# A change to a kernel

A Trainium2 kernel in Tile. Each change is traced through the code before it is run; then its result is given, and at the end why.

## The inputs

From the reference program:

~~~python
D_MODEL = 1024
BATCH = 1
SEQ = 512
DEPTH = 2
GLA_HEADS = 4
GLA_DK = 64
GLA_DV = 128
GLA_RANK = 16
GLA_TAU = 16.0
GLA_CHUNK = 64
DIFF_HEADS = 4
DIFF_DH = 64
DIFF_DV = 2 * DIFF_DH
Q_BLOCK = 128
A_QK = GLA_HEADS * GLA_DK
A_V = GLA_HEADS * GLA_DV
B_QK = DIFF_HEADS * 2 * DIFF_DH
B_V = DIFF_HEADS * DIFF_DV
EVEN_IN = 2 * A_QK + 2 * A_V + GLA_RANK + 2 * B_QK + B_V
EVEN_MIX = A_V + B_V
DIL_PATTERNS = ((128, 1), (512, 4), (2048, 16))
DIL_GROUPS = 3
DIL_HEADS = 4
DIL_DH = 128
ODD_IN = DIL_GROUPS * 3 * DIL_HEADS * DIL_DH
ODD_MIX = DIL_HEADS * DIL_DH
D_FF = 2816
CONV_W = 3
EPS = 1e-6
N_EVEN = (DEPTH + 1) // 2
N_ODD = DEPTH // 2
kernel_name = "hybrid_gla_diffattn_dilated_convffn"
_drawn_inputs = setup_inputs
def setup_inputs(seed: int = 0) -> dict:
    key = jax.random.key(seed)
    ks = iter(jax.random.split(key, 32))
    nrm = lambda shape, scale: jax.random.normal(next(ks), shape, jnp.float32) * scale
    gain = lambda shape: 1.0 + nrm(shape, 0.02)
    return {
        "x": nrm((BATCH, SEQ, D_MODEL), 1.0),
        "norm_mix": gain((DEPTH, D_MODEL)),
        "norm_ffn": gain((DEPTH, D_MODEL)),
        "ev_w_in": nrm((N_EVEN, D_MODEL, EVEN_IN), D_MODEL ** -0.5),
        "ev_w_a2": nrm((N_EVEN, GLA_RANK, A_QK), GLA_RANK ** -0.5),
        "ev_b_a": nrm((N_EVEN, A_QK), 0.1),
        "ev_gla_gain": gain((N_EVEN, GLA_DV)),
        "ev_dq_gain": gain((N_EVEN, DIFF_DH)),
        "ev_dk_gain": gain((N_EVEN, DIFF_DH)),
        "ev_lq1": nrm((N_EVEN, DIFF_DH), 0.1),
        "ev_lk1": nrm((N_EVEN, DIFF_DH), 0.1),
        "ev_lq2": nrm((N_EVEN, DIFF_DH), 0.1),
        "ev_lk2": nrm((N_EVEN, DIFF_DH), 0.1),
        "ev_diff_gain": gain((N_EVEN, DIFF_DV)),
        "ev_w_out": nrm((N_EVEN, EVEN_MIX, D_MODEL), EVEN_MIX ** -0.5),
        "od_w_in": nrm((N_ODD, D_MODEL, ODD_IN), D_MODEL ** -0.5),
        "od_q_gain": gain((N_ODD, DIL_DH)),
        "od_k_gain": gain((N_ODD, DIL_DH)),
        "od_w_out": nrm((N_ODD, ODD_MIX, D_MODEL), ODD_MIX ** -0.5),
        "ffn_w_up": nrm((DEPTH, D_MODEL, 2 * D_FF), D_MODEL ** -0.5),
        "ffn_conv_w": nrm((DEPTH, CONV_W, 1, 2 * D_FF), CONV_W ** -0.5),
        "ffn_conv_b": nrm((DEPTH, 2 * D_FF), 0.01),
        "ffn_w_down": nrm((DEPTH, D_FF, D_MODEL), D_FF ** -0.5),
    }
def setup_inputs(seed=0):
    import zlib
    import numpy as np
    out = dict(_drawn_inputs(seed))
    spreads = {}
    factors = {'norm_ffn': 3.058,
     'ev_b_a': 3.018,
     'ev_gla_gain': 6.433,
     'ev_dq_gain': 4.656,
     'ev_dk_gain': 5.064,
     'ev_lq1': 6.298,
     'ev_lk1': 8.0,
     'ev_diff_gain': 4.884,
     'od_q_gain': 8.0,
     'od_k_gain': 8.0,
     'ffn_conv_b': 6.316,
     'ev_lq2': 8.0,
     'ev_lk2': 8.0}
    for name, (base, spread) in spreads.items():
        noise = np.random.default_rng([zlib.crc32(name.encode()), seed]).standard_normal(out[name].shape)
        drawn = base * np.exp(spread * noise) if base else spread * noise
        out[name] = __import__('jax').numpy.asarray(drawn.astype(out[name].dtype))
    for name, factor in factors.items():
        out[name] = (out[name] * factor).astype(out[name].dtype)
    return out
~~~

## The kernel

This version passes the check below. Parts that the changes do not touch are left out, as marked.

~~~python
import heapq
from contextlib import ExitStack
import numpy as np
import concourse.bass as bass
import concourse.tile as tile
from concourse import mybir
from concourse._compat import with_exitstack
F32 = mybir.dt.float32
F32R = mybir.dt.float32r
I32 = mybir.dt.int32
AF = mybir.ActivationFunctionType
ALU = mybir.AluOpType
AX = mybir.AxisListType
PSUM = bass.MemoryType.PSUM
P = 128
S = 512
D = 1024
DC = D // P
NT = S // P
DFF = 2816
NF = DFF // P
EPS = 1e-6
NEG = -1e30
C_ID, C_LT, C_SM = 0, P, 2 * P
C_KEEP = C_SM + 8
C_E0, C_E1, C_B, C_SU, C_W0, C_W1, C_W2, C_MC, C_MB, C_MC2, C_MD = (C_KEEP + i * P for i in range(11))
C_N = C_MD + P
def constants():
    i = np.arange(P)
    col, row = i[None, :], i[:, None]
    same = (row // 64) == (col // 64)
    c = np.zeros((P, C_N), np.float32)
    c[:, C_ID:C_ID + P] = np.eye(P)
    c[:, C_E0:C_E0 + P] = np.where((col < 64) & (row <= col), -1 / 16, 0)
    c[:, C_E1:C_E1 + P] = np.where(col < 64, np.where((row > col) & (row < 64), 1 / 16, 0),
                                   np.where((row >= 64) & (row <= col), -1 / 16, 0))
    c[:, C_B:C_B + P] = np.where(same & (row <= col), 1 / 16, 0)
    c[:, C_SU:C_SU + P] = np.where(row > col, 1 / 16, 0)
    c[:, C_MC:C_MC + P] = np.where(col > row, NEG, 0)
    trow, tcol = (4 * (v % 32) + v // 32 for v in (row, col))
    c[:, C_MC2:C_MC2 + P] = np.where(tcol > trow, NEG, 0)
    c[:, C_MB:C_MB + P] = np.where(tcol < trow, NEG, 0)
    c[:, C_MD:C_MD + P] = np.where((row % 4 == col % 4) & (col <= row), 0, NEG)
    c[:, C_LT:C_LT + P] = np.where(row <= col, 1, 0)
    c[:, C_SM + 0] = 1 / 16
    c[:, C_SM + 1] = np.where(i < 64, 1 / 16, 0)
    c[:, C_SM + 2] = np.where(i < 64, 1, 0)
    c[:, C_SM + 3] = np.where(i < 64, 0.125, 0)
    c[:, C_SM + 4] = np.where(i < 64, 0, 0.125)
    c[:, C_SM + 5] = 1.0
    c[:, C_SM + 6] = EPS
    return c
GROUPS = ((0, 8), (8, 8), (16, 6))
LEAD = 2
HOME = 64
def weight_slabs():
    slabs = []
    def tok(w, c0, n):
        nk = 2 if n == 512 else 4
        slabs.extend((w, 0, k * P, nk, c0, n) for k in range(0, DC, nk))
    def ffn(i):
        for gi, (f0, n) in enumerate(GROUPS):
            for j in range(f0 + (gi > 0), f0 + n + (gi < 2)):
                slabs.extend(("ffn_w_up", i, 0, DC, half + j * P, P) for half in (0, DFF))
            slabs.extend(("ffn_w_down", i, f0 * P, n, c * P, P) for c in range(DC))
    for c0, n in ((2576, 512), (1280, 272), (1552, 512), (2064, 512), (0, 512), (512, 512), (1024, 256)):
        tok("ev_w_in", c0, n)
    for r0 in (512, 0):
        slabs.extend(("ev_w_out", 0, r0, 4, c0, 256) for c0 in range(0, D, 256))
    ffn(0)
# ... lines 71 to 75 left out
def lay_out(a):
    def cols(v):
        return np.moveaxis(v.reshape(*v.shape[:-1], -1, P), -1, 0).reshape(P, -1)
    two = [np.tile(a[k], 2) for k in ("ev_dq_gain", "ev_dk_gain")]
# ... lines 80 to 92 left out
def trunk_kernel(ctx: ExitStack, tc: tile.TileContext, x, weights, params, lqks, w_a2, consts, out):
    nc = tc.nc
    V, A, G, T = nc.vector, nc.scalar, nc.gpsimd, nc.tensor
    per = ctx.enter_context(tc.tile_pool(name="per", bufs=1))
    wp = ctx.enter_context(tc.tile_pool(name="wp", bufs=2))
    sm = ctx.enter_context(tc.tile_pool(name="sm", bufs=4))
    tmp = ctx.enter_context(tc.tile_pool(name="tmp", bufs=2))
    ps = ctx.enter_context(tc.tile_pool(name="ps", bufs=8, space=PSUM))
    dr = ctx.enter_context(tc.tile_pool(name="dr", bufs=1, space=bass.MemoryType.DRAM))
    ctx.enter_context(tc.manual_schedule(engines={T.engine}))
    def bank():
        return ps.tile([P, 512], F32, name="bank")
    LN_EXP = "natural_log_exp_and_others"
    A.preload_act_table_set(LN_EXP)
    cst = per.tile([P, HOME * 5], F32, name="cst")[:, :C_KEEP]
    ident = cst[:, C_ID:C_ID + P]
    ones = cst[:, C_SM + 5:C_SM + 6]
    def con(c0, n=P):
        return cst[:, c0:c0 + n]
    SLAB = 1088
    slabs = []
    off = 0
    for _, _, _, a, _, b in weight_slabs():
# ... lines 116 to 118 left out
    def load_next():
        src, a, b = slabs[len(loaded)]
        n = a * b
        raw = wp.tile([P, SLAB], F32, name="raw", bufs=3)
        hi = wp.tile([P, SLAB], F32R, name="hi", bufs=3)
        lo = wp.tile([P, SLAB], F32R, name="lo", bufs=3)
        cut = n if loaded else n // 2
        for c0 in range(0, n, cut):
            c1 = min(n, c0 + cut)
            nc.sync.dma_start(raw[:, c0:c1], src[:, c0:c1])
            r = A.activation(hi[:, c0:c1], raw[:, c0:c1], AF.Copy)
            if not loaded:
                tc.keep_in_program_order(r)
            V.tensor_tensor(out=lo[:, c0:c1], in0=raw[:, c0:c1], in1=hi.bitcast(F32)[:, c0:c1], op=ALU.subtract)
        v = [t[:, :n].rearrange("p (a b) -> p a b", a=a) for t in (hi, lo)]
        loaded.append(v)
    used = [0]
    def slab():
        i = used[0]
        used[0] += 1
        while len(loaded) < min(i + 3, len(slabs)):
            load_next()
        return loaded[i]
    xT = per.tile([P, DC, S], F32, name="xT")
    hhi = per.tile([P, DC, S], F32R, name="hhi")
    hlo = per.tile([P, DC, S], F32R, name="hlo")
    def split(hi, lo, src, gain):
        if gain is None:
            A.activation(hi, src, AF.Copy)
            V.tensor_tensor(out=lo, in0=src, in1=hi.bitcast(F32), op=ALU.subtract)
        else:
            A.activation(hi, src, AF.Copy, scale=gain)
            V.scalar_tensor_tensor(out=lo, in0=src, scalar=gain, in1=hi.bitcast(F32), op0=ALU.mult, op1=ALU.subtract)
    def rsqrt(dst, ss, scale, work=None):
        shape = list(dst.shape)
        a, y, u = work or (sm.tile(shape, F32, name=f"rs_{x}{shape[1]}") for x in "ayu")
        V.tensor_scalar(a, ss, scale, EPS, ALU.mult, ALU.add)
        A.activation(y, a, AF.Ln)
        A.activation(y, y, AF.Exp, scale=-0.5)
        V.tensor_tensor(out=u, in0=y, in1=y, op=ALU.mult)
        V.scalar_tensor_tensor(out=u, in0=u, scalar=-0.5, in1=a, op0=ALU.mult, op1=ALU.mult)
        V.scalar_tensor_tensor(out=dst, in0=u, scalar=1.5, in1=y, op0=ALU.add, op1=ALU.mult)
    V.memset(hhi[:, DC - 1].bitcast(F32), 1.0)
    warm = bank()
    for _ in range(9):
        T.matmul(warm, hhi[:, DC - 1, :P], hhi[:, DC - 1], start=True, stop=True)
    onesr = per.tile([P, P], F32R, name="onesr")
    V.memset(onesr.bitcast(F32), 1.0)
    def to_h(c, gain):
        split(hhi[:, c], hlo[:, c], xT[:, c], gain[:, c:c + 1])
    sqacc = [None]
    def sumsq(c, first):
        if first:
            sqacc[0] = per.tile([P, S], F32, name="sqacc", tag="row", bufs=1)
            tc.keep_in_program_order(A.activation(sqacc[0], xT[:, c], AF.Square))
        else:
            sq = tmp.tile([P, S], F32, name="sq")
            A.activation(sq, xT[:, c], AF.Square)
            V.tensor_tensor(out=sqacc[0], in0=sqacc[0], in1=sq, op=ALU.add)
    class Rstd:
        def __init__(self):
            self.r, self.pb, self.i = None, None, 0
        def add(self, views):
            if self.i == 0:
                self.pb = bank()
            for v in views:
                T.matmul(self.pb[:, self.i:self.i + 1], v, ones, start=(self.i == 0), stop=(self.i == NT - 1))
                self.i += 1
            if self.i == NT:
                self.r = per.tile([P, NT], F32, name="rstd4", bufs=2)
                rsqrt(self.r, self.pb[:, :NT], 1.0 / D)
    def rstd_rows(hi, lo):
        pb = bank()
        split(hi, lo, sqacc[0], None)
        for i, v in enumerate((hi, lo)):
            T.matmul(pb, onesr, v, start=(i == 0), stop=(i == 1))
        bc = per.tile([P, S], F32, name="rstd_bc", tag="row", bufs=1)
        a, y, u = (tmp.tile([P, S], F32, name="qn", bufs=3) for _ in range(3))
        rsqrt(bc, pb, 1.0 / D, (a, y, u))
        return bc
    prm = per.tile([P, 38], F32, name="prm")
# ... lines 200 to 205 left out
    conv = per.tile([P, 2, 4, 2 * NF], F32, name="conv")
    lam = per.tile([P, 40], F32, name="lam")[:, 0:1]
    def masked(out, sc, mask, nm):
        V.tensor_tensor_reduce(out=out, in0=sc, in1=mask, scale=-1.0, scalar=3e38, op0=ALU.add, op1=ALU.min,
                               accum_out=nm)
    now = [0.0]
    events = []
    count = [0]
    def at(delay, fn, tag):
        count[0] += 1
        heapq.heappush(events, (now[0] + delay, count[0], tag, fn))
    def fire():
        while events and events[0][0] <= now[0]:
            heapq.heappop(events)[3]()
    def pe(us):
        now[0] += us
    def run(steps):
        for us in steps:
            pe(us)
            fire()
    def drain(tag):
        while any(e[2] == tag for e in events):
            e = heapq.heappop(events)
            now[0] = max(now[0], e[0])
            e[3]()
    PASS = 0.216 / 512
    def tok_gemm(n, lhs, evict, before=None, chunkwise=False):
        ps = [bank() for _ in range(NT)]
        nsl = 4 if n == 512 else 2
        kper = DC // nsl
        for s in range(nsl):
            whi, wlo = slab()
            if before is not None:
                before(s)
            by_chunk = chunkwise and s == 0
            for step in range(kper * NT // 2):
                for u in range(2):
                    k, t = divmod(2 * step + u, NT) if by_chunk else ((2 * step + u) % kper, (2 * step + u) // kper)
                    kc = s * kper + k
                    for j, (a, b) in enumerate(((hhi, whi), (hhi, wlo), (hlo, whi)) if by_chunk else
                                               ((hhi, whi), (hlo, whi), (hhi, wlo))):
                        T.matmul(ps[t][:, :n], lhs(a[:, kc], t), b[:, k, :n],
                                 start=(kc == 0 and j == 0), stop=(kc == DC - 1 and j == 2))
                    if s == nsl - 1 and k == kper - 1:
                        evict(t, ps[t])
                if by_chunk or (2 * step + 2) % kper == 0:
                    yield 3 * (2 if by_chunk else kper) * n * PASS
    def nat(v, t):
        return v[:, t * P:(t + 1) * P]
    def feat_gemm(nk, ncol, rhi, rlo, evict):
        whi, wlo = slab()
        for d in range(ncol // P):
            ps = bank()
            for k in range(nk):
                for j, (w, r) in enumerate(((whi, rhi), (wlo, rhi), (whi, rlo))):
                    T.matmul(ps, w[:, k, d * P:(d + 1) * P], r(k), start=(k == 0 and j == 0),
                             stop=(k == nk - 1 and j == 2))
            evict(d, ps)
            yield 3 * nk * 512 * PASS
    def add_x(d, ps):
        V.tensor_tensor(out=xT[:, d], in0=xT[:, d], in1=ps, op=ALU.add)
    def heads(v, n=4):
        return v.rearrange("p (h d) -> p h d", h=n)
    def norm_scale(src, nh, r=None):
        sq = tmp.tile([P, S], F32, name="sq")
# ... lines 271 to 274 left out
        ss = sm.tile([P, nh], F32, name=f"ss{nh}")
        V.tensor_reduce(out=ss, in_=heads(sq, nh), axis=AX.X, op=ALU.add)
        rr = sm.tile([P, nh], F32, name=f"rr{nh}")
# ... lines 278 to 281 left out
    def transposes(src):
        pt = bank()
        for h in range(4):
            T.transpose(pt[:, h * P:(h + 1) * P], src[:, h * P:(h + 1) * P], ident)
        pe(0.43)
        return heads(pt)
    def qk_evict(dst, gain, nh, r, tag, then=None, put=None):
        def f(t, ps):
            rr = norm_scale(ps, nh, r(t))
            qn = tmp.tile([P, S], F32, name="qn", bufs=3)
            V.tensor_tensor(out=heads(qn, nh), in0=heads(ps, nh),
                            in1=rr.unsqueeze(2).to_broadcast([P, nh, 512 // nh]), op=ALU.mult)
            def tr():
                pt = transposes(qn)
                to = dst[:, :, t * P:(t + 1) * P]
                if put is not None:
                    to, pt = put(dst, t), pt.rearrange("p h (t l) -> p h t l", t=NT)
                if gain is None:
                    A.activation(to, pt, AF.Copy)
                else:
                    A.activation(to, pt, AF.Copy, scale=gain)
                if then is not None:
                    then(t)
            at(6.5 + t, tr, tag)
        return f
    def scaled(dst, r, c0=0, n=512, then=None):
        def f(t, ps):
            A.activation(dst[:, t, c0:c0 + n], ps[:, :n], AF.Copy, scale=r(t))
            if then is not None:
                then(t)
        return f
    rs4 = Rstd()
    def r0(t):
        return rs4.r[:, t:t + 1]
    with tc.tile_pool(name="m0", bufs=1) as m0, tc.tile_pool(name="t0", bufs=2) as t0:
        def t8(name, dt=F32):
            return m0.tile([P, 4, 512], dt, name=name, tag="t8", bufs=8)
        def t2(shape, name):
            return t0.tile(shape, F32, name=name, tag="t2", bufs=9)
        wide = m0.tile([P, 4 * P], F32, name="wide")
        tri = m0.tile([P, 4, P], F32R, name="tri")
        lqk, tr4 = t2([P, 4, 64], "lqk"), t2([P, 4, P], "tr4")
        def load_params():
            L = nc.sync
            L.dma_start(cst, consts[:, :C_KEEP])
            L.dma_start(tr4, consts[:, C_E0:C_W0].rearrange("p (a b) -> p a b", a=4))
            L.dma_start(wide, consts[:, C_W0:C_MC + P])
            L.dma_start(lqk, lqks.to_broadcast([P, 4, 64]))
            L.dma_start(conv.rearrange("p i q c -> p (i q c)"), params[:, 38:])
        def prepare_params():
            V.tensor_scalar(prm[:, 34:35], prm[:, 34:35], prm[:, 35:36], float(P) ** -0.5, ALU.mult, ALU.mult)
            V.tensor_scalar(prm[:, 36:37], prm[:, 36:37], prm[:, 37:38], 0.125, ALU.mult, ALU.mult)
            V.tensor_scalar(prm[:, 33:34], prm[:, 33:34], 1.0 - (0.8 - 0.6), None, ALU.mult)
            V.tensor_copy(tri, tr4)
            lp = t2([P, 2, 64], "lp")
            le = t2([P, 2], "le")
            lv = lqk.rearrange("p (m q) d -> p m q d", q=2)
            V.tensor_tensor(out=lp, in0=lv[:, :, 0], in1=lv[:, :, 1], op=ALU.mult)
            V.tensor_reduce(out=le, in_=lp, axis=AX.X, op=ALU.add)
            A.activation(le, le, AF.Exp)
            V.tensor_scalar(lam, le[:, 0:1], le[:, 1:2], 0.8 - 0.6, ALU.subtract, ALU.add)
# ... lines 343 to 353 left out
        def before(s):
            if s < 3:
                for c in (2 * s + 2, 2 * s + 3):
                    to_h(c, gmix[0])
            for c in range(max(0, 2 * s - 2), 2 * s if s < 3 else DC):
                sumsq(c, c == 0)
            if s == 2:
                load_params()
                at(6.0, prepare_params, "params")
            if s == 3:
                at(2.0, lambda: rs4.add([nat(sqacc[0], t) for t in range(NT)]), "params")
        bv, qT, kT, aqk, ag, ohi, olo, av = (t8("bv"), t8("qT"), t8("kT"), t8("aqk"), t8("ag"), t8("ohi", F32R),
                                             t8("olo", F32R), t8("av"))
        wa2 = m0.tile([32, 256], F32, name="wa2")
        V.memset(wa2, 0.0)
        G.dma_start(wa2[0:17], w_a2)
        ar = m0.tile([P, NT, 32], F32, name="ar")
        V.memset(ar, 0.0)
        V.memset(ar[:, :, 16:17], 1.0)
        def head_norm(src, n, dst_hi, dst_lo, gain, gate, tag):
            rr = norm_scale(src, 4)
            if gate is not None:
                V.tensor_tensor(out=src, in0=src, in1=gate, op=ALU.mult)
            on = tmp.tile([P, S], F32, name="qn", bufs=3)
            V.tensor_tensor(out=heads(on), in0=heads(src), in1=rr.unsqueeze(2).to_broadcast([P, 4, P]), op=ALU.mult)
            def tr():
                split(dst_hi[:, :, n * P:(n + 1) * P], dst_lo[:, :, n * P:(n + 1) * P], transposes(on), gain)
            at(7.5, tr, tag)
        FILL = 1.2
        SLOPE = 0.55
        DTR = 5.5
        DPV = 2.5
        def diff_scores(i):
            n, h = divmod(i, 4)
            nk = (n + 1) * P
            pr, zs = [], []
            for m in range(2):
                sc = bank()
                rs = slice(64 * m, 64 * m + 64)
                T.matmul(sc[:, :nk], qT[rs, h, n * P:(n + 1) * P], kT[rs, h, :nk], start=True, stop=True)
                pe(4 * nk * PASS)
                nm = sm.tile([P, 16], F32, name="nm")[:, 0:1]
                p = t2([P, 512], f"p{m}")
                masked(p[:, :nk], sc[:, :nk], wide[:, 4 * P - nk:], nm)
                z = sm.tile([P, 1], F32, name=f"z{m}")
                A.activation(p[:, :nk], p[:, :nk], AF.Exp, bias=nm, scale=-1.0, accum_out=z)
                V.reciprocal(z, z)
                pr.append(p)
                zs.append(z)
            V.tensor_scalar(zs[1], zs[1], lam, None, ALU.mult)
            V.tensor_scalar(pr[1][:, :nk], pr[1][:, :nk], zs[1], None, ALU.mult)
            V.scalar_tensor_tensor(out=pr[0][:, :nk], in0=pr[0][:, :nk], scalar=zs[0], in1=pr[1][:, :nk],
                                   op0=ALU.mult, op1=ALU.subtract)
            at(DTR, lambda: diff_tr(n, h, pr[0]), "diff")
            if i < 15:
                at(FILL + SLOPE * (n + 1), lambda: diff_scores(i + 1), "diff")
        def diff_tr(n, h, w):
            nk = (n + 1) * P
            pt = bank()
            for j in range(n + 1):
                T.transpose(pt[:, j * P:(j + 1) * P], w[:, j * P:(j + 1) * P], ident)
            pe(0.107 * (n + 1))
            wT = t2([P, 512], "wT")
            A.activation(wT[:, :nk], pt[:, :nk], AF.Copy)
            at(DPV, lambda: diff_pv(n, h, wT), "diff")
        po = {}
        def diff_pv(n, h, wT):
# ... lines 421 to 426 left out
            if h == 3:
                o = t0.tile([P, 512], F32, name="o")
# ... lines 429 to 432 left out
        def after_k(t):
            if t == NT - 1:
                at(1.0, lambda: diff_scores(0), "diff")
        la = m0.tile([P, NT, 2, 256], F32R, name="la")
        dd = m0.tile([P, NT, 8], F32, name="dd")
        St = m0.tile([P, 4, P], F32, name="St")
        Ss = m0.tile([P, 4, P], F32, name="Ss")
        scl = m0.tile([P, 4], F32, name="scl")
        V.memset(scl, 1.0)
        ltm = con(C_LT).bitcast(I32)[:, None, :].to_broadcast([P, 4, P])
        def agr_evict(t, ps):
            A.activation(ar[:, t, 0:16], ps[:, 256:272], AF.Copy, scale=r0(t))
            scaled(ag, r0, 256, 256)(t, ps)
            at(1.0, lambda: decay1(t), "gla")
        def decay1(t):
            pt = bank()
            T.transpose(pt[:32, :P], ar[:, t], ident)
            pe(0.1)
            arT = t0.tile([32, P], F32, name="arT", bufs=1)
            V.tensor_copy(arT, pt[:32, :P])
            at(2.0, lambda: decay2(t, arT), "gla")
        def decay2(t, arT):
# ... lines 455 to 463 left out
            y2 = t2([P, 4, 2, 64], "y2")
            for u in range(2):
                V.scalar_tensor_tensor(out=y2[:, :, u], in0=heads(y), scalar=0.0, in1=heads(e), op0=ALU.min,
                                       op1=ALU.subtract)
            split(heads(la[:, t, 0]), heads(la[:, t, 1]), y2[:, :, 0], None)
            at(4.0, lambda: decay3(t, y2), "gla")
        def decay3(t, y2):
            pd = bank()
            for h in range(4):
                T.matmul(pd[:, 2 * h:2 * h + 2], y2[:, h], con(C_SM, 2), start=(h == 0), stop=(h == 3))
            pe(0.3)
            A.activation(dd[:, t], pd[:, :8], AF.Exp)
        GTICK = 6.0
        def gla_sums(n):
            pe_, pb = bank(), bank()
            for b, q0 in ((pe_, 0), (pb, 2)):
                for u in range(2):
                    for m in range(2):
                        T.matmul(b[:, u * 256:u * 256 + 256], tri[:, q0 + u], la[:, n, m], start=(u == 0 and m == 0),
                                 stop=(u == 1 and m == 1))
            pe(0.87)
            ee = t2([P, 2, 4, 64], "ee")
            eb = t2([P, 2, 4, 64], "eb")
            A.activation(ee.rearrange("p a h d -> p (a h d)"), pe_, AF.Exp)
            A.activation(eb.rearrange("p a h d -> p (a h d)"), pb, AF.Exp)
            q = heads(aqk[:, n, 0:256])
            k = heads(aqk[:, n, 256:512])
            ks = t2([P, 4, 2, 64], "ks")
            qs = t2([P, 4, 2, 64], "qs")
            V.scalar_tensor_tensor(out=ks[:, :, 0], in0=ee[:, 0], scalar=con(C_SM + 2, 1), in1=k, op0=ALU.mult,
                                   op1=ALU.mult)
            V.tensor_tensor(out=ks[:, :, 1], in0=ee[:, 1], in1=k, op=ALU.mult)
            for u in range(2):
                V.scalar_tensor_tensor(out=qs[:, :, u], in0=eb[:, 0], scalar=con(C_SM + 3 + u, 1), in1=q,
                                       op0=ALU.mult, op1=ALU.mult)
            kd = None
            if n < NT - 1:
                kd = t2([P, 4, 2, 64], "kd")
                for u in range(2):
                    V.tensor_tensor(out=kd[:, :, u], in0=eb[:, 1], in1=k, op=ALU.mult)
            at(5.0, lambda: gla_tr(n, ks, qs, kd), "gla")
            if n < NT - 1:
                at(GTICK, lambda: gla_sums(n + 1), "gla")
        def gla_tr(n, ks, qs, kd):
            ksT = t2([P, 4, P], "ksT")
            qsT = t2([P, 4, P], "qsT")
            A.activation(ksT, transposes(ks.rearrange("p h a d -> p (h a d)")), AF.Copy)
            V.tensor_copy(qsT, transposes(qs.rearrange("p h a d -> p (h a d)")))
            at(3.0, lambda: gla_att(n, ksT, qsT, kd), "gla")
        def gla_att(n, ksT, qsT, kd):
            pa = bank()
            for h in range(4):
                T.matmul(pa[:, h * P:(h + 1) * P], ksT[:, h], qsT[:, h], start=(h == 0), stop=(h == 3))
            pe(0.87)
            att = t2([P, 4, P], "att")
            G.memset(att, 0.0)
            V.copy_predicated(out=att, mask=ltm, data=heads(pa))
            when_landed(lambda: gla_out(n, att, qsT, kd))
        landed = []
        waiting = []
        def when_landed(fn):
            if len(landed) == 2:
                at(3.0, fn, "gla")
            else:
                waiting.append(fn)
        def landing(t):
            if t == NT - 1:
                landed.append(1)
                if len(landed) == 2:
                    for i, fn in enumerate(waiting):
                        at(1.0 + 3 * i, fn, "gla")
        def gla_out(n, att, qsT, kd):
            po = bank()
            for h in range(4):
                hs = slice(h * P, (h + 1) * P)
                T.matmul(po[:, hs], att[:, h], av[:, n, hs], start=(h == 0), stop=(h == 3 and n == 0))
                if n > 0:
                    T.matmul(po[:, hs], qsT[:, h], Ss[:, h], start=False, stop=(h == 3))
            pe(0.87 if n == 0 else 1.75)
            o = t0.tile([P, 512], F32, name="o")
            A.activation(o, po, AF.Copy)
            if n < NT - 1:
                V.tensor_copy(scl[64:128, :], dd[64:128, n + 1].rearrange("p (h u) -> p h u", u=2)[:, :, 1])
                pv = bank()
                for h in range(4):
                    hs = slice(h * P, (h + 1) * P)
                    T.matmul(pv[:, hs], kd[:, h], av[:, n, hs], start=(h == 0), stop=(h == 3))
                pe(1.6)
                pvv = heads(pv)
                if n == 0:
                    V.tensor_copy(St, pvv)
                else:
                    for h in range(4):
                        V.scalar_tensor_tensor(out=St[:, h], in0=St[:, h], scalar=dd[:, n, 2 * h:2 * h + 1],
                                               in1=pvv[:, h], op0=ALU.mult, op1=ALU.add)
                for h in range(4):
                    V.tensor_scalar(Ss[:, h], St[:, h], scl[:, h:h + 1], None, ALU.mult)
            head_norm(o, n, oahi, oalo, g_gla, ag[:, n], "gla")
        def agr1_evict(t, ps):
            scaled(ag, r0, 0, 256)(t, ps)
            if t == NT - 1:
                A.activation(ag.rearrange("p t d -> p (t d)"), ag.rearrange("p t d -> p (t d)"), AF.Silu)
                tc.keep_in_program_order(A.preload_act_table_set(LN_EXP))
            landing(t)
        def late(t, ps):
            at(8.0, lambda: scaled(bv, r0)(t, ps), "params")
        run(tok_gemm(512, nat, late, before, chunkwise=True))
        run(tok_gemm(272, nat, agr_evict))
        run(tok_gemm(512, nat, qk_evict(qT, g_dqk, 8, r0, "diff")))
        run(tok_gemm(512, nat, qk_evict(kT, None, 8, r0, "diff", after_k)))
        run(tok_gemm(512, nat, scaled(aqk, r0)))
        oahi, oalo = t8("oahi", F32R), t8("oalo", F32R)
        run(tok_gemm(512, nat, scaled(av, r0, then=landing)))
        run(tok_gemm(256, nat, agr1_evict))
        for half, (hi, lo) in enumerate(((ohi, olo), (oahi, oalo))):
            drain(("diff", "gla")[half])
            for c0 in range(0, DC, 2):
                def ev(d, ps, c0=c0, half=half):
                    add_x(c0 + d, ps)
                    if half == 1:
                        to_h(c0 + d, gffn[0])
                        sumsq(c0 + d, c0 + d == 0)
                run(feat_gemm(4, 256, lambda k: hi[:, k], lambda k: lo[:, k], ev))
    def ffn(i, done):
        with tc.tile_pool(name=f"f{i}", bufs=2) as fp:
            def up(j):
                whi, wlo = slab()
                ps = bank()
                for kc in range(DC):
                    for m, (w, r) in enumerate(((whi, hhi), (wlo, hhi), (whi, hlo))):
                        T.matmul(ps, w[:, kc], r[:, kc], start=(kc == 0 and m == 0),
                                 stop=(kc == DC - 1 and m == 2))
                pe(3 * DC * 512 * PASS)
                return ps
            def conv3(ps, j, name):
                u = fp.tile([P, S], F32, name="u" + name)
                c = fp.tile([P, S], F32, name="c" + name)
                V.tensor_tensor(out=u, in0=ps, in1=bc, op=ALU.mult)
                cw = [conv[:, i, q, j:j + 1] for q in range(4)]
                A.activation(c, u, AF.Identity, bias=cw[3], scale=cw[2])
                V.scalar_tensor_tensor(out=c[:, 1:], in0=u[:, :S - 1], scalar=cw[1], in1=c[:, 1:], op0=ALU.mult,
                                       op1=ALU.add)
                V.scalar_tensor_tensor(out=c[:, 2:], in0=u[:, :S - 2], scalar=cw[0], in1=c[:, 2:], op0=ALU.mult,
                                       op1=ALU.add)
                return c
            ghi, glo = {}, {}
            def gate(j, pg, pv):
                cg = conv3(pg, j, "g")
                cv = conv3(pv, NF + j, "v")
                silu = A.activation(cg, cg, AF.Silu)
                if j == NF - 1:
                    tc.keep_in_program_order(A.preload_act_table_set(LN_EXP))
                V.tensor_tensor(out=cv, in0=cg, in1=cv, op=ALU.mult)
                ghi[j] = fp.tile([P, S], F32R, name="ghi", bufs=10)
                glo[j] = fp.tile([P, S], F32R, name="glo", bufs=10)
                split(ghi[j], glo[j], cv, None)
            def chunk(j):
                pg = up(j)
                gate(j, pg, up(NF + j))
                fire()
            def down(gi):
                f0, n = GROUPS[gi]
                last = gi == len(GROUPS) - 1
                def part(c, w, ps, ks, ts=slice(0, S)):
                    for k in ks:
                        for m, (a, b) in enumerate(((w[0], ghi), (w[1], ghi), (w[0], glo))):
                            T.matmul(ps[:, ts], a[:, k], b[f0 + k][:, ts], start=(k == 0 and m == 0),
                                     stop=(k == n - 1 and m == 2))
                    pe(3 * len(ks) * (ts.stop - ts.start) * PASS)
                def end(c, ps, ts=slice(0, S)):
                    V.tensor_tensor(out=xT[:, c, ts], in0=xT[:, c, ts], in1=ps[:, ts], op=ALU.add)
                    if last:
                        done(c, ts)
# ... lines 637 to 654 left out
            bc = rstd_rows(*(fp.tile([P, S], F32R, name=f"sq{x}", bufs=1) for x in ("hi", "lo")))
# ... lines 656 to 662 left out
    def by_res(v):
        return v.rearrange("p (l r) -> p r l", r=4)
    def done0(c, ts):
        hi, lo = (v[:, c].rearrange("p (r l) -> p r l", r=4) for v in (hhi, hlo))
        split(hi, lo, by_res(xT[:, c]), gmix[1][:, c:c + 1])
        sumsq(c, c == 0)
    ffn(0, done0)
    rs1s = Rstd()
    def make_rs(s):
        if s in (1, 2):
            rs1s.add([by_res(sqacc[0])[:, t] for t in (2 * s - 2, 2 * s - 1)])
    def rs1(t):
        return rs1s.r[:, t:t + 1]
    with tc.tile_pool(name="m1", bufs=1) as m1:
        def t8(name, dt=F32):
            return m1.tile([P, 4, 512], dt, name=name, tag="t8", bufs=4)
        st0 = m1.tile([P, HOME], F32, name="st0")[:, :8 * NT].rearrange("p (t a h) -> p t a h", t=NT, a=2)
        st12 = m1.tile([P, NT, 2, 2, 4], F32, name="st12")
        st = [st0, st12[:, :, 0], st12[:, :, 1]]
        masks = m1.tile([P, 4, P], F32, name="masks")
        nc.sync.dma_start(masks, consts[:, C_MC:].rearrange("p (a b) -> p a b", a=4))
        PR = [m1.tile([P, 4, 7, P], F32, name="PR0")] + [m1.tile([P, 4, NT, P], F32, name=f"PR{g}") for g in (1, 2)]
        vts = [m1.tile([P, NT, 512], F32, name=f"vt{g}") for g in range(3)]
        fac = []
        def probs(dst, sc, g, t, h):
            nk = sc.shape[1]
            m = masks[:, 3 - nk // P:3].rearrange("p a b -> p (a b)") if g == 0 else masks[:, 3 * (g - 1)]
            nm = st[g][:, t, 0, h:h + 1]
            masked(dst, sc, m, nm)
            A.activation(dst, dst, AF.Exp, bias=nm, scale=-1.0, accum_out=st[g][:, t, 1, h:h + 1])
# ... lines 693 to 721 left out
        s0 = m1.tile([P, HOME], F32, name="s0")[:, :8 * NT].rearrange("p (t a h) -> p t a h", t=NT, a=2)
        f0 = m1.tile([P, HOME], F32, name="f0")[:, :NT * 4].rearrange("p (t h) -> p t h", t=NT)
        d0 = dr.tile([P, NT, 8], F32, name="d0")
        e0 = dr.tile([P, NT, 4], F32, name="e0")
        def residues():
            G.dma_start(d0, st0.rearrange("p t a h -> p t (a h)"))
            for t in range(NT):
                G.dma_start(s0[32 * t:32 * t + 32].rearrange("p r a h -> p r (a h)"),
                            d0.rearrange("(r l) t c -> t l r c", r=4)[t])
        def factors():
            sn = [s0, st[1], st[2]]
            mx = m1.tile([P, NT, 4], F32, name="mx")
            V.tensor_tensor(out=mx, in0=sn[0][:, :, 0], in1=sn[1][:, :, 0], op=ALU.min)
            V.tensor_tensor(out=mx, in0=mx, in1=sn[2][:, :, 0], op=ALU.min)
            eg = m1.tile([P, 3, NT, 4], F32, name="eg")
# ... lines 737 to 739 left out
            den = m1.tile([P, NT, 4], F32, name="den")
            dt = m1.tile([P, NT, 4], F32, name="dt")
# ... lines 742 to 754 left out
        def weigh(g, h):
# ... lines 756 to 759 left out
            def tr():
                for b0 in range(0, nb, 4):
                    n = min(4, nb - b0)
                    pt = bank()
                    for b in range(n):
                        T.transpose(pt[:, b * P:(b + 1) * P], PR[g][:, h, b0 + b], ident)
                    pe(0.107 * n)
                    A.activation(PR[g][:, h, b0:b0 + n].rearrange("p b k -> p (b k)"), pt[:, :n * P], AF.Copy)
            at(1.5, tr, "weigh")
        def pv(h):
            po = bank()
            n0 = po.rearrange("p (t l r) -> p t r l", t=NT, r=4)
            n12 = by_res(po)
            blocks = [(g, b) for g in range(3) for b in range(7 if g == 0 else 4)]
            for i, (g, b) in enumerate(blocks):
                t, kb = ((b + 1) // 2, b // 2) if g == 0 else (b, b)
                to, w = (n0[:, t], PR[g][:, h, b].rearrange("p (r l) -> p r l", r=4)) if g == 0 else \
                    (n12[:, t], PR[g][:, h, b])
                T.matmul(to, vts[g][:, kb, h * P:(h + 1) * P], w, start=(i == 0), stop=(i == len(blocks) - 1))
            pe(0.218 * len(blocks))
            return po
        def after_k(g, q, k):
            def f(t):
                if t == NT - 1:
                    at(2.5 if g == 0 else 1.0, lambda: scores(g, 0, q, k), "scores")
            return f
        def by_tile(dst, r):
            return dst.rearrange("p h (t r l) -> p r h t l", t=NT, r=4)[:, r]
        def values0(r, ps):
            vs = m1.tile([P, 512], F32, name="vs", bufs=2)
            A.activation(vs, ps, AF.Copy, scale=rs1(r))
            for t in range(NT):
                G.dma_start(vts[0][32 * r:32 * r + 32, t], vs[32 * t:32 * t + 32])
# ... lines 793 to 805 left out
        for c0 in range(0, DC, 2):
            def ev1(d, ps, c0=c0):
                add_x(c0 + d, ps)
                to_h(c0 + d, gffn[1])
                sumsq(c0 + d, c0 + d == 0)
            run(feat_gemm(4, 256, lambda k: o1hi[:, k], lambda k: o1lo[:, k], ev1))
    def done1(c, ts):
        A.dma_start(out[c, :, ts], xT[:, c, ts])
    ffn(1, done1)
def kernel(**inputs):
# ... lines 816 to 819 left out
    for name, a in lay_out(inputs).items():
        a = np.ascontiguousarray(a)
        arrays[f"in_{name}_dram"] = a
        args.append(nc.dram_tensor(f"in_{name}_dram", a.shape, mybir.dt.from_np(a.dtype), kind="ExternalInput").ap())
    args.append(nc.dram_tensor("out_0_dram", (DC, P, S), F32, kind="ExternalOutput").ap())
# ... lines 825 to 830 left out
~~~

## The check

Each version is built for the chip and then run in the instruction-level simulator with its race detector on. The run must end, and the outputs must be finite and agree with the reference within bounds. A version can fail by a data race, a semaphore race, a deadlock, NaN or inf, wrong values, a read of memory that it has not written, or a refusal by the build. The simulator fills memory that was never written with NaN and refuses most reads of bytes that still belong to an earlier tile. Tile gives a tile its slot at its first write; tiles of one tag take their slots in the order in which the code first writes them, while other ready work may be reordered; a deadlock over slots is found when the kernel is built.

## Change 1, to the kernel above

~~~diff
--- before.py
+++ after.py
@@ -23,7 +23,7 @@
 NEG = -1e30
 C_ID, C_LT, C_SM = 0, P, 2 * P
 C_KEEP = C_SM + 8
-C_E0, C_E1, C_B, C_SU, C_W0, C_W1, C_W2, C_MC, C_MB, C_MC2, C_MD = (C_KEEP + i * P for i in range(11))
+C_TR, _, _, _, C_W0, C_W1, C_W2, C_MC, C_MB, C_MC2, C_MD = (C_KEEP + i * P for i in range(11))
 C_N = C_MD + P
 def constants():
     i = np.arange(P)
@@ -31,22 +31,19 @@
     same = (row // 64) == (col // 64)
     c = np.zeros((P, C_N), np.float32)
     c[:, C_ID:C_ID + P] = np.eye(P)
-    c[:, C_E0:C_E0 + P] = np.where((col < 64) & (row <= col), -1 / 16, 0)
-    c[:, C_E1:C_E1 + P] = np.where(col < 64, np.where((row > col) & (row < 64), 1 / 16, 0),
-                                   np.where((row >= 64) & (row <= col), -1 / 16, 0))
-    c[:, C_B:C_B + P] = np.where(same & (row <= col), 1 / 16, 0)
-    c[:, C_SU:C_SU + P] = np.where(row > col, 1 / 16, 0)
+    e0 = np.where(row <= col, -1 / 16, 0)
+    e1 = np.where(col < 64, np.where((row > col) & (row < 64), 1 / 16, 0),
+                  np.where((row >= 64) & (row <= col), -1 / 16, 0))
+    b = np.where(same & (row <= col), 1 / 16, 0)
+    su = np.where(row > col, 1 / 16, 0)
+    cu = np.where(row <= col, 1 / 16, 0)
+    c[:, C_TR:C_TR + 4 * P] = np.concatenate([e0[:, :64], e1, su, b[:, 64:], b[:, :64], cu[:, 64:]], axis=1)
     c[:, C_MC:C_MC + P] = np.where(col > row, NEG, 0)
     trow, tcol = (4 * (v % 32) + v // 32 for v in (row, col))
     c[:, C_MC2:C_MC2 + P] = np.where(tcol > trow, NEG, 0)
     c[:, C_MB:C_MB + P] = np.where(tcol < trow, NEG, 0)
     c[:, C_MD:C_MD + P] = np.where((row % 4 == col % 4) & (col <= row), 0, NEG)
     c[:, C_LT:C_LT + P] = np.where(row <= col, 1, 0)
-    c[:, C_SM + 0] = 1 / 16
-    c[:, C_SM + 1] = np.where(i < 64, 1 / 16, 0)
-    c[:, C_SM + 2] = np.where(i < 64, 1, 0)
-    c[:, C_SM + 3] = np.where(i < 64, 0.125, 0)
-    c[:, C_SM + 4] = np.where(i < 64, 0, 0.125)
     c[:, C_SM + 5] = 1.0
     c[:, C_SM + 6] = EPS
     return c
@@ -63,8 +60,11 @@
             for j in range(f0 + (gi > 0), f0 + n + (gi < 2)):
                 slabs.extend(("ffn_w_up", i, 0, DC, half + j * P, P) for half in (0, DFF))
             slabs.extend(("ffn_w_down", i, f0 * P, n, c * P, P) for c in range(DC))
-    for c0, n in ((2576, 512), (1280, 272), (1552, 512), (2064, 512), (0, 512), (512, 512), (1024, 256)):
-        tok("ev_w_in", c0, n)
+    for c0, n in ((2576, 512), (1552, 512), (2064, 512), (0, 512), (1280, 272), (512, 512), (1024, 256)):
+        if c0 == 0:
+            slabs.extend(("ev_w_in", 0, 0, DC, c * P, P) for c in range(4))
+        else:
+            tok("ev_w_in", c0, n)
     for r0 in (512, 0):
         slabs.extend(("ev_w_out", 0, r0, 4, c0, 256) for c0 in range(0, D, 256))
     ffn(0)
@@ -187,9 +187,10 @@
             if self.i == NT:
                 self.r = per.tile([P, NT], F32, name="rstd4", bufs=2)
                 rsqrt(self.r, self.pb[:, :NT], 1.0 / D)
-    def rstd_rows(hi, lo):
+    def rstd_rows(hi, lo, parted=False):
         pb = bank()
-        split(hi, lo, sqacc[0], None)
+        if not parted:
+            split(hi, lo, sqacc[0], None)
         for i, v in enumerate((hi, lo)):
             T.matmul(pb, onesr, v, start=(i == 0), stop=(i == 1))
         bc = per.tile([P, S], F32, name="rstd_bc", tag="row", bufs=1)
@@ -260,8 +261,10 @@
                 for j, (w, r) in enumerate(((whi, rhi), (wlo, rhi), (whi, rlo))):
                     T.matmul(ps, w[:, k, d * P:(d + 1) * P], r(k), start=(k == 0 and j == 0),
                              stop=(k == nk - 1 and j == 2))
+                if nk > 4 and k % 2 == 1 and k < nk - 1:
+                    yield 6 * 512 * PASS
             evict(d, ps)
-            yield 3 * nk * 512 * PASS
+            yield 3 * (2 if nk > 4 else nk) * 512 * PASS
     def add_x(d, ps):
         V.tensor_tensor(out=xT[:, d], in0=xT[:, d], in1=ps, op=ALU.add)
     def heads(v, n=4):
@@ -324,7 +327,7 @@
         def load_params():
             L = nc.sync
             L.dma_start(cst, consts[:, :C_KEEP])
-            L.dma_start(tr4, consts[:, C_E0:C_W0].rearrange("p (a b) -> p a b", a=4))
+            L.dma_start(tr4, consts[:, C_TR:C_W0].rearrange("p (a b) -> p a b", a=4))
             L.dma_start(wide, consts[:, C_W0:C_MC + P])
             L.dma_start(lqk, lqks.to_broadcast([P, 4, 64]))
             L.dma_start(conv.rearrange("p i q c -> p (i q c)"), params[:, 38:])
@@ -351,6 +354,11 @@
                         load_next()
             if i in (1, 2):
                 load_next()
+        rows = []
+        def rows_begin():
+            hi, lo = (t2([P, 512], f"sq{x}").bitcast(F32R) for x in ("hi", "lo"))
+            split(hi, lo, sqacc[0], None)
+            at(5.0, lambda: rows.append(rstd_rows(hi, lo, True)), "params")
         def before(s):
             if s < 3:
                 for c in (2 * s + 2, 2 * s + 3):
@@ -362,6 +370,7 @@
                 at(6.0, prepare_params, "params")
             if s == 3:
                 at(2.0, lambda: rs4.add([nat(sqacc[0], t) for t in range(NT)]), "params")
+                at(9.0, rows_begin, "params")
         bv, qT, kT, aqk, ag, ohi, olo, av = (t8("bv"), t8("qT"), t8("kT"), t8("aqk"), t8("ag"), t8("ohi", F32R),
                                              t8("olo", F32R), t8("av"))
         wa2 = m0.tile([32, 256], F32, name="wa2")
@@ -434,12 +443,12 @@
             if t == NT - 1:
                 at(1.0, lambda: diff_scores(0), "diff")
         la = m0.tile([P, NT, 2, 256], F32R, name="la")
-        dd = m0.tile([P, NT, 8], F32, name="dd")
-        St = m0.tile([P, 4, P], F32, name="St")
-        Ss = m0.tile([P, 4, P], F32, name="Ss")
-        scl = m0.tile([P, 4], F32, name="scl")
-        V.memset(scl, 1.0)
-        ltm = con(C_LT).bitcast(I32)[:, None, :].to_broadcast([P, 4, P])
+        dd = m0.tile([P, HOME], F32, name="dd")[:, :2 * NT].rearrange("p (n f) -> p n f", f=2)
+        St = m0.tile([P, 2, 2, P], F32, name="St")
+        qd = m0.tile([P, 2, 2, 2, 64], F32, name="qd")
+        V.memset(St, 0.0)
+        V.memset(qd, 0.0)
+        ltm = con(C_LT).bitcast(I32).rearrange("p (c q) -> p c q", c=2)
         def agr_evict(t, ps):
             A.activation(ar[:, t, 0:16], ps[:, 256:272], AF.Copy, scale=r0(t))
             scaled(ag, r0, 256, 256)(t, ps)
@@ -461,64 +470,62 @@
             V.scalar_tensor_tensor(out=e, in0=y, scalar=-1.0, in1=y, op0=ALU.mult, op1=ALU.min)
             A.activation(e, e, AF.Exp)
             A.activation(e, e, AF.Ln, bias=1.0)
-            y2 = t2([P, 4, 2, 64], "y2")
-            for u in range(2):
-                V.scalar_tensor_tensor(out=y2[:, :, u], in0=heads(y), scalar=0.0, in1=heads(e), op0=ALU.min,
-                                       op1=ALU.subtract)
-            split(heads(la[:, t, 0]), heads(la[:, t, 1]), y2[:, :, 0], None)
-            at(4.0, lambda: decay3(t, y2), "gla")
-        def decay3(t, y2):
-            pd = bank()
-            for h in range(4):
-                T.matmul(pd[:, 2 * h:2 * h + 2], y2[:, h], con(C_SM, 2), start=(h == 0), stop=(h == 3))
-            pe(0.3)
-            A.activation(dd[:, t], pd[:, :8], AF.Exp)
+            V.scalar_tensor_tensor(out=y, in0=y, scalar=0.0, in1=e, op0=ALU.min, op1=ALU.subtract)
+            split(la[:, t, 0], la[:, t, 1], y, None)
         GTICK = 6.0
         def gla_sums(n):
-            pe_, pb = bank(), bank()
-            for b, q0 in ((pe_, 0), (pb, 2)):
-                for u in range(2):
-                    for m in range(2):
-                        T.matmul(b[:, u * 256:u * 256 + 256], tri[:, q0 + u], la[:, n, m], start=(u == 0 and m == 0),
-                                 stop=(u == 1 and m == 1))
-            pe(0.87)
-            ee = t2([P, 2, 4, 64], "ee")
-            eb = t2([P, 2, 4, 64], "eb")
-            A.activation(ee.rearrange("p a h d -> p (a h d)"), pe_, AF.Exp)
-            A.activation(eb.rearrange("p a h d -> p (a h d)"), pb, AF.Exp)
-            q = heads(aqk[:, n, 0:256])
-            k = heads(aqk[:, n, 256:512])
-            ks = t2([P, 4, 2, 64], "ks")
-            qs = t2([P, 4, 2, 64], "qs")
-            V.scalar_tensor_tensor(out=ks[:, :, 0], in0=ee[:, 0], scalar=con(C_SM + 2, 1), in1=k, op0=ALU.mult,
-                                   op1=ALU.mult)
-            V.tensor_tensor(out=ks[:, :, 1], in0=ee[:, 1], in1=k, op=ALU.mult)
-            for u in range(2):
-                V.scalar_tensor_tensor(out=qs[:, :, u], in0=eb[:, 0], scalar=con(C_SM + 3 + u, 1), in1=q,
-                                       op0=ALU.mult, op1=ALU.mult)
+            ts = slice(n * P, (n + 1) * P)
+            ks = [t2([P, 512], f"ks{f}") for f in range(2)]
+            for f in range(2):
+                px = bank()
+                for m in range(2):
+                    T.matmul(px, la[:, n, m, f * P:(f + 1) * P], tri, start=(m == 0), stop=(m == 1))
+                ee = t2([P, 512], f"ee{f}")
+                A.activation(ee, px, AF.Exp)
+                q, k = aqk[:, f, ts], aqk[:, 2 + f, ts]
+                V.tensor_tensor(out=ks[f][:, :64], in0=ee[:, :64], in1=k[:, :64], op=ALU.mult)
+                V.tensor_tensor(out=ks[f][:, 64:192], in0=ee[:, 64:192], in1=k, op=ALU.mult)
+                if n < NT - 1:
+                    V.tensor_tensor(out=ks[f][:, 192:320], in0=ee[:, 192:320], in1=k, op=ALU.mult)
+                for c in range(2):
+                    e0 = 320 + 64 * (1 - c)
+                    for e in range(2):
+                        rs = slice(64 * e, 64 * e + 64)
+                        V.tensor_tensor(out=qd[rs, f, c, e], in0=ee[rs, e0:e0 + 64], in1=q[rs, c * 64:c * 64 + 64],
+                                        op=ALU.mult)
+                if n > 0:
+                    V.tensor_tensor(out=ks[f][:, 320:448], in0=ee[:, 384:512], in1=q, op=ALU.mult)
+                V.tensor_copy(dd[:, n, f:f + 1], ee[:, 511:512])
+            pe(0.91)
+            at(5.0, lambda: gla_att(n, ks), "gla")
+            if n < NT - 1:
+                at(GTICK, lambda: gla_sums(n + 1), "gla")
+        def gla_att(n, ks):
             kd = None
             if n < NT - 1:
-                kd = t2([P, 4, 2, 64], "kd")
-                for u in range(2):
-                    V.tensor_tensor(out=kd[:, :, u], in0=eb[:, 1], in1=k, op=ALU.mult)
-            at(5.0, lambda: gla_tr(n, ks, qs, kd), "gla")
-            if n < NT - 1:
-                at(GTICK, lambda: gla_sums(n + 1), "gla")
-        def gla_tr(n, ks, qs, kd):
-            ksT = t2([P, 4, P], "ksT")
-            qsT = t2([P, 4, P], "qsT")
-            A.activation(ksT, transposes(ks.rearrange("p h a d -> p (h a d)")), AF.Copy)
-            V.tensor_copy(qsT, transposes(qs.rearrange("p h a d -> p (h a d)")))
-            at(3.0, lambda: gla_att(n, ksT, qsT, kd), "gla")
-        def gla_att(n, ksT, qsT, kd):
+                pt = bank()
+                for f in range(2):
+                    T.transpose(pt[:, f * P:(f + 1) * P], ks[f][:, 192:320], ident)
+                kd = t2([P, 2, P], "kd")
+                A.activation(kd, pt[:, :2 * P].rearrange("p (f d) -> p f d", f=2), AF.Copy)
+                pe(0.22)
             pa = bank()
-            for h in range(4):
-                T.matmul(pa[:, h * P:(h + 1) * P], ksT[:, h], qsT[:, h], start=(h == 0), stop=(h == 3))
+            pav = pa.rearrange("p (f c n) -> p f c n", f=2, c=2)
+            for f in range(2):
+                T.matmul(pav[:64, f, 0], ks[f][:, :64], qd[:, f, 0].rearrange("p e q -> p (e q)"), start=(f == 0),
+                         stop=False)
+                T.matmul(pav[:, f, 1], ks[f][:, 64:192], qd[:, f, 1].rearrange("p e q -> p (e q)"), start=False,
+                         stop=(f == 1))
             pe(0.87)
             att = t2([P, 4, P], "att")
             G.memset(att, 0.0)
-            V.copy_predicated(out=att, mask=ltm, data=heads(pa))
-            when_landed(lambda: gla_out(n, att, qsT, kd))
+            for f in range(2):
+                for c in range(2):
+                    rs = slice(0, 64 * (c + 1))
+                    V.copy_predicated(out=att[rs, 2 * f:2 * f + 2, c * 64:c * 64 + 64],
+                                      mask=ltm[rs, c][:, None, :].to_broadcast([64 * (c + 1), 2, 64]),
+                                      data=pav[rs, f, c].rearrange("p (e q) -> p e q", e=2))
+            when_landed(lambda: gla_out(n, att, ks, kd))
         landed = []
         waiting = []
         def when_landed(fn):
@@ -532,32 +539,33 @@
                 if len(landed) == 2:
                     for i, fn in enumerate(waiting):
                         at(1.0 + 3 * i, fn, "gla")
-        def gla_out(n, att, qsT, kd):
+        def gla_out(n, att, ks, kd):
             po = bank()
             for h in range(4):
                 hs = slice(h * P, (h + 1) * P)
                 T.matmul(po[:, hs], att[:, h], av[:, n, hs], start=(h == 0), stop=(h == 3 and n == 0))
-                if n > 0:
-                    T.matmul(po[:, hs], qsT[:, h], Ss[:, h], start=False, stop=(h == 3))
+            if n > 0:
+                for f in range(2):
+                    T.matmul(po[:, f * 256:f * 256 + 256], ks[f][:, 320:448], St[:, f].rearrange("p e v -> p (e v)"),
+                             start=False, stop=(f == 1))
             pe(0.87 if n == 0 else 1.75)
             o = t0.tile([P, 512], F32, name="o")
             A.activation(o, po, AF.Copy)
             if n < NT - 1:
-                V.tensor_copy(scl[64:128, :], dd[64:128, n + 1].rearrange("p (h u) -> p h u", u=2)[:, :, 1])
                 pv = bank()
-                for h in range(4):
-                    hs = slice(h * P, (h + 1) * P)
-                    T.matmul(pv[:, hs], kd[:, h], av[:, n, hs], start=(h == 0), stop=(h == 3))
-                pe(1.6)
-                pvv = heads(pv)
-                if n == 0:
-                    V.tensor_copy(St, pvv)
-                else:
-                    for h in range(4):
-                        V.scalar_tensor_tensor(out=St[:, h], in0=St[:, h], scalar=dd[:, n, 2 * h:2 * h + 1],
-                                               in1=pvv[:, h], op0=ALU.mult, op1=ALU.add)
-                for h in range(4):
-                    V.tensor_scalar(Ss[:, h], St[:, h], scl[:, h:h + 1], None, ALU.mult)
+                pvv = pv.rearrange("p (f e v) -> p f e v", f=2, e=2)
+                for f in range(2):
+                    T.matmul(pv[:, f * 256:f * 256 + 256], kd[:, f], av[:, n, f * 256:f * 256 + 256], start=(f == 0),
+                             stop=(f == 1))
+                pe(0.87)
+                for f in range(2):
+                    for e in range(2):
+                        rs = slice(64 * e, 64 * e + 64)
+                        if n == 0:
+                            V.tensor_copy(St[rs, f, e], pvv[rs, f, e])
+                        else:
+                            V.scalar_tensor_tensor(out=St[rs, f, e], in0=St[rs, f, e], scalar=dd[rs, n, f:f + 1],
+                                                   in1=pvv[rs, f, e], op0=ALU.mult, op1=ALU.add)
             head_norm(o, n, oahi, oalo, g_gla, ag[:, n], "gla")
         def agr1_evict(t, ps):
             scaled(ag, r0, 0, 256)(t, ps)
@@ -568,10 +576,16 @@
         def late(t, ps):
             at(8.0, lambda: scaled(bv, r0)(t, ps), "params")
         run(tok_gemm(512, nat, late, before, chunkwise=True))
-        run(tok_gemm(272, nat, agr_evict))
         run(tok_gemm(512, nat, qk_evict(qT, g_dqk, 8, r0, "diff")))
         run(tok_gemm(512, nat, qk_evict(kT, None, 8, r0, "diff", after_k)))
-        run(tok_gemm(512, nat, scaled(aqk, r0)))
+        for d in range(4):
+            def ev_qk(_, ps, d=d):
+                if d < 2:
+                    V.scalar_tensor_tensor(out=aqk[:, d], in0=ps, scalar=0.125, in1=rows[0], op0=ALU.mult, op1=ALU.mult)
+                else:
+                    V.tensor_tensor(out=aqk[:, d], in0=ps, in1=rows[0], op=ALU.mult)
+            run(feat_gemm(DC, P, lambda k: hhi[:, k], lambda k: hlo[:, k], ev_qk))
+        run(tok_gemm(272, nat, agr_evict))
         oahi, oalo = t8("oahi", F32R), t8("oalo", F32R)
         run(tok_gemm(512, nat, scaled(av, r0, then=landing)))
         run(tok_gemm(256, nat, agr1_evict))
~~~

### Trace

1. Hunks in order.
- Constants: the four 128-column blocks become one 512-column `C_TR` = [e0 64, e1 128, su 128, b 64, b 64, cu 64]; `C_SM+0..4` become zero.
- `weight_slabs`: reordered; columns 0..511 load as four [8,128] slabs.
- `rstd_rows`: `parted` skips the split; `bc` keeps tag "row", bufs=1.
- `feat_gemm`: extra yields for nk>4.
- `load_params`: rename.
- `rows_begin`: two "t2" tiles bitcast to F32R, split of `sqacc[0]`, then `rstd_rows`; queued at s==3.
- New shapes `dd` [P,4,2], `St` [P,2,2,P], `qd` [P,2,2,2,64] (m0, one slot); `ltm` [P,2,64].
- `decay3` and `y2` removed; `gla_sums`, `gla_att`, `gla_out` rewritten feature-major, `gla_tr` removed.
- Main sequence: four `feat_gemm` write `aqk` scaled by `rows[0]`; the 272 gemm moves after them.

2. Slab order against use: 2576 (bv), 1552 (qT), 2064 (kT), four slabs for aqk (1024 ≤ `SLAB` 1088), 1280/272, 512, 1024/256. The run order is the same sequence.

3. Tag "row", one slot. Can `bc` take the slot? Readers of `sqacc`: `rs4.add` at +2 and `split` in `rows_begin` at +9. Slab 3 yields four times 3·2·512·PASS = 1.3, so `rs4.add` fires inside it. `rows_begin` fires about 3.8 into the qT gemm, `rstd_rows` about 9.1 in. `bc` is written by `rsqrt` after all `sqacc` readers. It is read by `ev_qk` three gemms later, and the next `sqacc` comes in the out-projection, after those reads. No cycle, and `rows[0]` exists before d=0.

4. PSUM "bank", 8 slots, at `rstd_rows`: four `late` banks, evicted at about +4.1..+8, four qT banks, and `rs4.pb`. The ninth waits on `rs4.pb`, freed by vector work, or on a `late` eviction on the scalar engine that needs only `rs4.r`. Neither waits on later tensor instructions.

5. Operands. `T.matmul(px, la[:, n, m, f*P:(f+1)*P], tri)`: both F32R, K=128 tokens, M=128, N=512, one bank. The transposes take F32 SBUF. Vector ops on `rs` use the same partitions for both SBUF inputs, so no quadrant mismatch arises. Each PSUM-reading vector op has one PSUM input. `hi`/`lo` are F32 tiles viewed as F32R; the compute write from `split` rounds, and the printed lines show no refusal for certain.

6. `ks[f]` coverage. Written: 0:64, 64:192, 192:320 (n<3), 320:448 (n>0). Read: :64 and 64:192 always, 192:320 under n<3, 320:448 under n>0. Every read is covered.

7. `pa` accumulation. The first matmul `pav[:64, 0, 0]` has `start=True` with M=64. The Trainium skill, PSUM page, states that the first matmul clears the bits over the bank only in the quadrants it writes, here partitions 0..63. Next, `pav[:, 0, 1]` with `start=False` writes 128 partitions at columns 128:256, and `pav[:, 1, 1]` columns 384:512. Partitions 64..127 keep bits set by earlier full-bank gemm groups in that physical bank. The matmul therefore adds onto the earlier tile's finite data. `copy_predicated` with c=1 reads `rs = 0:128` of exactly those columns, so the diagonal block of the second chunk would be polluted.

8. How does step 7 show? The earlier user of the bank may have written bits everywhere (gemm banks, 512 columns) or left some clear. Many users are full 512-column groups. The accumulate is a read of bytes from an earlier tile. It is met either as a refused read of stale bytes or as wrong values. It occurs from n=0.

9. `qd`, single slot, and event order. `gla_sums(n)` writes `qd`; after `pe(0.91)` it queues `gla_att(n)` at +5.0 and `gla_sums(n+1)` at +6.0. The heap order puts att(n) first, so the read is traced before the overwrite. The off-diagonal halves stay at the `V.memset(qd, 0.0)` value. This closes.

10. Arithmetic. Columns: e0[:64] at 0:64, e1 at 64:192, su at 192:320, b[:,64:] at 320:384, b[:,:64] at 384:448, cu[:,64:] at 448:512. For c=0, e0=384 gives b[:, :64], the cumulative sum within chunk 0. For c=1, e0=320 gives the cumulative sum within chunk 1. `ee[:, 384:512]` = b[:,:64] (equal to cu for tokens <64) plus cu[:,64:], the full cumulative decay for q against the state. `ee[:,511]` is the full tile decay. `su` gives the decay to tile end. The state update and head-to-column layout (`St[rs,f,e]`, with zero off-diagonals from the memset) are consistent. The 0.125 moved into `ev_qk`. Apart from step 7 the values agree.

11. `po`: h=0 starts over all 128 partitions, later columns overwrite, and the state matmuls accumulate on set bits. `pv` has M=128 at start. Both are sound.

12. Tag "t2", 9 slots. The decay chain now starts late, since the 272 gemm ends just before av. `gla_sums(0)` is presumably triggered in the left-out lines of `decay2`; that is not visible. Held until `gla_out(n)`: ks×2, att, kd = 4 per n; `ee`×2 are transient. `gla_out` waits for `landed` = 2, after the av gemm (about 20.7) and the 256 gemm (about 10.4), some 31 later. With GTICK≈6 plus pe time, sums 0, 1 and 2 are all traced within that window if sums(0) starts within about 10 of the 272 gemm's end. Held after att(1): 8. Sums(2) then needs ee0 and ks0 together: 10 > 9. A slot is released only by `gla_out(0)`, whose matmuls come later in the tensor engine's program order (`manual_schedule`).

13. Check step 12 against the passing code. There, ks and qs are freed after the transposes, and att, qsT and kd are held, 3 per n. Now timing: decay1(3) about +1 after the 272 gemm, decay2(3) about +3, sums(0) a few units later, at perhaps 5–8. Sums(1) falls at about 13–15, sums(2) at 20–22, att(2) at 26–28, all before landing at about 31. In sums(2) the vector write to ks0 blocks. ee1 then has no slot, so its `px` bank is held. att(2)'s transposes on the tensor engine read ks[192:320] and come before the `gla_out(0)` matmuls, which closes a cycle. Diff attention tiles (p0, p1, wT) may also still be live. The trigger delay is unseen, so this stays probable rather than certain.

14. Weighing. A slot deadlock is found at build and would be met first, but it depends on the hidden trigger time. The stale accumulation in `pa` partitions 64..127 follows from printed lines on nearly every schedule. The printed delays make the cycle of step 13 likely: landing comes about 31 after the earliest start, and att(2) is about 19 plus pe time after sums(0). The forecast is a deadlock at build, with the PSUM fault behind it.

Verdict before the run: it deadlocks (chance of passing: 6 in 100).

### Result

The version read memory that it had not written, or went out of bounds.

~~~text
RuntimeError: Attempt to read data for psum tensor bank_1871 (id: 106) accessed memory that's potentially conflicting with
  - bank_1627 (line 104, id: 92)
~~~

## Trying a fix

Step 7 of the trace found this fault. bank_1871 is likely `pa`, whose second matmul accumulates into partitions 64..127 that the 64-partition `start=True` never covered; bank_1627 is the earlier tile still owning bytes there. The repair starts, and may end, the group on 128 partitions.

~~~diff
--- before.py
+++ after.py
@@ -512,9 +512,8 @@
             pa = bank()
             pav = pa.rearrange("p (f c n) -> p f c n", f=2, c=2)
-            for f in range(2):
-                T.matmul(pav[:64, f, 0], ks[f][:, :64], qd[:, f, 0].rearrange("p e q -> p (e q)"), start=(f == 0),
-                         stop=False)
-                T.matmul(pav[:, f, 1], ks[f][:, 64:192], qd[:, f, 1].rearrange("p e q -> p (e q)"), start=False,
-                         stop=(f == 1))
+            for i, (f, c) in enumerate(((0, 1), (0, 0), (1, 0), (1, 1))):
+                n0, n1 = ((0, 64), (64, 192))[c]
+                T.matmul(pav[:n1 - n0, f, c], ks[f][:, n0:n1], qd[:, f, c].rearrange("p e q -> p (e q)"),
+                         start=(i == 0), stop=(i == 3))
             pe(0.87)
             att = t2([P, 4, P], "att")
~~~

The first matmul now clears the written bits of all four quadrants. The other three write disjoint columns whose bits are clear, so they overwrite, and the last again spans 128 partitions. No tile, event or operand changes, so slots stay as built. The read of `copy_predicated` stays inside written columns and partitions. What remains is a numerical or race fault that the stopped run hid, in the rewritten state path or the new row scaling; the recounted arithmetic agrees. Chance of passing: 85 in 100.

The patched version passed the check.

The run confirms the cause: with `(0, 1)` first, the check passes, and no second fault was hidden; the patched version was not run on a chip. The patch cures the fault. It swaps the first two of four matmuls of one engine and moves `start=True` to the one on 128 partitions; it adds no wait, and gives up no overlap and no part of the change. The last matmul spanned 128 partitions before the patch as well, so the pass does not show that this is needed. The message does not name `pa`, but the patch changes only the matmuls into `pa`, and the refused access is gone.

## Why change 1 failed

The rule that decides comes from the Trainium skill, page "PSUM — Partial Sum Buffer": a group's first matmul clears the written-bits of its bank only in the 32-partition quadrants it writes, and a later matmul without that flag adds where a bit is set. Before the change, the first matmul wrote `pa[:, h * P:(h + 1) * P]` on all 128 partitions.

A chip would be harmed (not run). The simulator stops with an error, whereas the page says the chip raises none and gives wrong numbers, here in `att` through `copy_predicated`.

The trace in hindsight. Step 7 found the fault, and its columns recount correctly. Step 14 ranked it second: "The forecast is a deadlock at build". That rested on step 12, "`gla_sums(0)` is presumably triggered in the left-out lines of `decay2`", and on step 13's "at perhaps 5–8". No printed line calls `gla_sums(0)`, and the printed tail of `decay2` ends at `split`.

The count 10 > 9 is itself false: `gla_out` reads `ks` only under `if n > 0`, so after `gla_att(0)` only `att` and `kd` of n=0 stay held. That leaves 6 held after att(1), not 8, and `ee0` and `ks0` of `gla_sums(2)` make 8. Step 13's "3 per n" fails in the same way at n=0, where the old `gla_out` does not read `qsT`. Nor can a guessed start time establish that `gla_sums(2)` precedes `gla_out(0)`. The failing version built and reached the simulator, and the patched version keeps the same "t2" tiles and passes, so that deadlock does not exist.

Step 8 left the fault as "a refused read of stale bytes or as wrong values". The check's text says most reads of an earlier tile's bytes are refused, and the printed message settles it as the refused read. In step 3, `ev_qk` first runs in the second gemm after the qT gemm, not three gemms later. In step 14, the queued delays from `gla_sums(0)` to `gla_att(2)` are 6.0 + 6.0 + 5.0 = 17 before `pe` time, not 19.

To carry over. When several matmuls share one PSUM bank under a single `start=True` and do not all write the same partitions, check that the starting matmul covers every quadrant the later ones write, or that the written-bits in the other quadrants are already clear. Rank such a fault, shown by printed lines, above a slot deadlock whose timing depends on an unprinted trigger.
